# A change to a kernel

A Trainium2 kernel in Tile. Each change is traced through the code before it is run; then its result is given, and at the end why.

## The inputs

From the reference program:

~~~python
D_MODEL = 1024
BATCH = 1
SEQ = 1024
DEPTH = 2
DEC_BATCH = 8
DEC_SEQ = 4
PAST_LEN = 1024
PAGE_SIZE = 128
HEAD_DIM = 64
SB_HEADS = 8
SB_WIDTH = SB_HEADS * HEAD_DIM
SB_BIAS_INIT = -6.0
LRU_WIDTH = D_MODEL // 2
LRU_BLOCKS = 8
LRU_BLOCK_W = LRU_WIDTH // LRU_BLOCKS
CONV_W = 4
RGLRU_C = 8.0
DIL_HEADS = D_MODEL // HEAD_DIM
DIL_WIDTH = DIL_HEADS * HEAD_DIM
DIL_PAIRS = ((128, 1), (512, 4), (2048, 16))
DIL_MAX_WINDOW = 2048
D_FF = 4 * D_MODEL
REL_BUCKETS = 32
REL_MAX_DIST = 2048
Q_BLOCK = 128
NORM_EPS = 1e-6
N_EVEN = (DEPTH + 1) // 2
N_ODD = DEPTH // 2
AB_IN_WIDTH = 3 * SB_WIDTH + 2 * LRU_WIDTH
kernel_name = 'hybrid_sb_rglru_dilated_decode_step'
~~~

The reference program's inputs, by name, type and shape:

~~~text
x_prompt: float32 [1, 1024, 1024]
x_sample: float32 [8, 4, 1024]
cache_sb_k: float32 [1, 80, 128, 8, 64]
cache_sb_v: float32 [1, 80, 128, 8, 64]
state_conv: float32 [1, 8, 3, 512]
state_lru: float32 [1, 8, 512]
cache_dil_k: float32 [1, 8, 1024, 16, 64]
cache_dil_v: float32 [1, 8, 1024, 16, 64]
page_table: int32 [8, 8]
rel_bias: float32 [32, 16]
norm_mix: float32 [2, 1024]
norm_ffn: float32 [2, 1024]
norm_final: float32 [1024]
w_in_ab: float32 [1, 1024, 2560]
sb_bias: float32 [1, 8]
conv_w: float32 [1, 4, 512]
conv_b: float32 [1, 512]
lru_wa: float32 [1, 8, 64, 64]
lru_ba: float32 [1, 512]
lru_wx: float32 [1, 8, 64, 64]
lru_bx: float32 [1, 512]
lru_lambda: float32 [1, 512]
w_out_ab: float32 [1, 1024, 1024]
w_in_c: float32 [1, 1024, 3072]
w_out_c: float32 [1, 1024, 1024]
w_ff1: float32 [2, 1024, 4096]
w_ff2: float32 [2, 4096, 1024]
~~~

## The kernel

This version passes the check below. Parts that the changes do not touch are left out, as marked.

~~~python
# ... lines 1 to 4 stand in the diff
import concourse.bass as bass
import concourse.tile as tile
from concourse import mybir
F = mybir.dt.float32
R = mybir.dt.float32r
I32 = mybir.dt.int32
AF = mybir.ActivationFunctionType
OP = mybir.AluOpType
PSUM = bass.MemoryType.PSUM
DRAM = bass.MemoryType.DRAM
D = 1024
SEQ = 1024
NS = 32
NT = SEQ + NS
CW = NT // 3
HD = 64
# ... lines 21 to 32 left out
class Later:
    def __init__(self, fn, args):
        self.fn, self.args = fn, args
    def run(self):
        fn, self.fn = self.fn, None
        if fn:
            fn(*self.args)
class Trunk:
    def __init__(self, tc, ins, outs):
        self.tc = tc
        self.nc = tc.nc
        self.pe = 0
        self.due = []
        self.pause0 = (0, 0, 0)
        self.nws = 12
        self.cost = (123.5, 212, 101.4)
        self.ahead = 5
# ... lines 50 to 56 stand in the diff
        self.wraw = 8000
        self.pause = (5000, 10000, 4000, 5000, 8000)
        self.i = ins
        self.o = outs
        self.n = 0
        self.nmm = 2
    def passed(self, n):
        self.pe += n
        while self.due and self.due[0][0] <= self.pe:
            heappop(self.due)[2].run()
    def mm(self, out, w, x, start, stop):
        self.nc.tensor.matmul(out, w, x, start=start, stop=stop)
        n = int(np.prod(x.shape[1:]))
        self.passed(n if x.dtype == R else 4 * n)
    def tr(self, out, x, ident):
        self.nc.tensor.transpose(out, x, ident)
        self.passed(2 * x.shape[0])
    def after(self, cols, fn, *args):
        t = Later(fn, args)
        self.n += 1
        heappush(self.due, (self.pe + cols, self.n, t))
        return t
    def settle(self):
        while self.due:
            heappop(self.due)[2].run()
    def nm(self, s):
        self.n += 1
        return f"{s}_{self.n}"
    def pool(self, name, bufs=1, space=None, side=None):
        kw = {} if space is None else {"space": space}
        if side is not None:
            kw["side"] = side
        if space is None:
            kw["reuse_waits"] = "tile"
        return self.tc.tile_pool(name=name, bufs=bufs, **kw)
    def ps(self, shape, tag, bufs):
        return self.psum.tile(shape, F, name=self.nm(tag), tag=tag, bufs=bufs)
    def mm_ps(self, shape):
        return self.ps(shape, "mm", self.nmm)
    def qk_ps(self, shape):
        return self.ps(shape, "tr", 4)
    def tr_ps(self, shape):
        return self.ps(shape, "tr", 4)
    def sz_ps(self, shape):
        return self.ps(shape, "sz", 1)
# ... lines 102 to 108 stand in the diff
        kb = h.shape[1]
        for c in (slice(0, kb // 2), slice(kb // 2, kb)):
            self.nc.scalar.activation(h[:, c], s[:, c], AF.Copy)
        self.nc.gpsimd.tensor_sub(l, s, f32(h))
    def weights(self, src, kb, cols, split=None):
        w = self.load_w(src, kb, cols)
        self.split_w(*w)
        return w[1:]
    def mm3(self, ps, terms):
        n = len(terms)
        for i, (wh, wl, xh, xl) in enumerate(terms):
            mm = self.mm
            mm(ps, wh, xh, start=i == 0, stop=False)
            mm(ps, wh, xl, start=False, stop=False)
# ... lines 123 to 133 stand in the diff
        return xh, xl
    def norm_block(self, k, h, g, st):
        nc = self.nc
        if k == 0:
            st["acc"] = self.hp.tile([128, NT], F, name=self.nm("acc"), tag="acc", bufs=1)
            st["xh"], st["xl"] = self.new_x()
            nc.scalar.activation(st["acc"], h, AF.Square)
        else:
            sq = self.hp.tile([128, NT], F, name=self.nm("sq"), tag="sq", bufs=1)
            nc.scalar.activation(sq, h, AF.Square)
            nc.gpsimd.tensor_add(st["acc"], st["acc"], sq)
        xh, xl = st["xh"][k], st["xl"][k]
        nc.scalar.activation(xh, h, AF.Copy, scale=g[:, k:k + 1])
        nc.vector.scalar_tensor_tensor(xl, h, g[:, k:k + 1], f32(xh), op0=OP.mult, op1=OP.subtract)
    def norm_finish(self, st):
        nc = self.nc
# ... lines 150 to 156 left out
        rstd = self.rp.tile([128, NT], F, name=self.nm("rstd"), tag="rstd", bufs=1)
# ... lines 158 to 167 left out
    def rsqrt9(self, ps):
        nc = self.nc
        m = self.sm.tile([128, 9], F, name=self.nm("ms"), tag="ms", bufs=2)
        r = self.sm.tile([128, 9], F, name=self.nm("rs"), tag="rs", bufs=2)
        t = self.sm.tile([128, 9], F, name=self.nm("rt"), tag="rt", bufs=2)
        nc.vector.memset(m, 1.0)
        nc.vector.tensor_scalar(m[:, :8], ps[:, :8], 1.0 / D, EPS, op0=OP.mult, op1=OP.add)
        nc.vector.tensor_scalar(m[:NS, 8:9], ps[:NS, 8:9], 1.0 / D, EPS, op0=OP.mult, op1=OP.add)
        nc.scalar.activation(t, m, AF.Sqrt)
        nc.vector.reciprocal(r, t)
        nc.vector.tensor_mul(t, r, r)
        nc.vector.tensor_mul(t, t, m)
        nc.vector.tensor_scalar(t, t, -0.5, 1.5, op0=OP.mult, op1=OP.add)
        nc.vector.tensor_mul(r, r, t)
        return r
    def run(self):
        tc, nc = self.tc, self.nc
        with ExitStack() as es:
            self.cp = es.enter_context(self.pool("cst"))
# ... lines 187 to 192 stand in the diff
            self.hs = [self.dp.tile([8, 128, NT], F, name=f"hs{l}") for l in range(2)]
            self.mix = [self.dp.tile([8, 128, NT], F, name=f"mix{l}") for l in range(2)]
            with self.pool("h0") as hp:
                self.hp = hp
                st = self.load_x(self.hs[0])
            st = self.layer0(st, st["rstd"])
            self.bias_vec()
            self.layer1(st, st["rstd"])
    def consts(self):
        nc, cp = self.nc, self.cp
        self.ident = cp.tile([128, 128], F, name="ident")
        nc.sync.dma_start(self.ident, self.i["c_id"])
        self.ones = cp.tile([128, 2], F, name="ones")
        nc.vector.memset(self.ones, 1.0)
        self.pk = cp.tile([128, PKW], F, name="pk")
        nc.sync.dma_start(self.pk, self.i["c_pack"])
# ... lines 209 to 227 left out
    def load_x(self, hs):
        nc, hp = self.nc, self.hp
        xt = []
        xs = hp.tile([NS, D], F, name="xs")
        for t in range(8):
            x = hp.tile([128, D], F, name=f"xt{t}")
            nc.sync.dma_start(x, self.i["x_prompt"][0, t * 128:(t + 1) * 128, :])
            xt.append(x)
            if t == 0:
                gr = hp.tile([8, D], F, name="grow")
# ... lines 238 to 240 left out
                vr = hp.tile([40, LRU], F, name="vrow")
# ... lines 242 to 257 left out
        h = [hp.tile([128, NT], F, name=f"h{k}") for k in range(8)]
        for half in range(2):
# ... lines 260 to 269 left out
            if half == 0:
# ... lines 271 to 273 left out
                for k in range(8):
                    nc.vector.tensor_copy(h[k][:, SEQ:], p[:, k, :])
        for k in range(8):
            self.norm_block(k, h[k], self.g[:, 0], st)
            nc.sync.dma_start(hs[k], h[k])
        st["rstd"] = self.norm_finish(st)
        return st
    def project(self, st, w, evac):
        wh, wl = w
        for c in range(3):
            s = slice(c * CW, (c + 1) * CW)
            ps = self.mm_ps([128, CW])
            yield from self.mm3(ps, [(wh[:, k], wl[:, k], st["xh"][k][:, s], st["xl"][k][:, s]) for k in range(8)])
            evac(ps, s)
            yield 0, 0
    def lru_phase(self, st, rstd):
# ... lines 290 to 292 left out
        with self.pool("lru") as lp:
            def T(tag, bufs=2, dtype=F, shape=(128, NT)):
                return lp.tile(list(shape), dtype, name=self.nm(tag), tag=tag, bufs=bufs)
            bd = []
            for nme in ("lru_wa", "lru_wx"):
                for f in range(4):
# ... lines 299 to 302 left out
                    bd.append(t)
            lam = V[:, :, 39]
            sp = T("sp", 1, shape=(128, 6, 4))
            ab, s_, z, z2, p, sp4 = (sp[:, j] for j in range(6))
# ... lines 307 to 320 left out
            for f in range(4):
                xr, g = T("xr", 2), T("g", 2)
                for dst, col in ((xr, 3 * 512 + f * 128), (g, 4 * 512 + f * 128)):
                    w = self.weights(win[:, :, col:col + 128], 8, 128)
# ... lines 325 to 336 left out
    def lru_block(self, f, xr, g, bd, sp4, oc, T):
# ... lines 338 to 340 left out
        xrs = xr[:, SEQ:].rearrange("p (b t) -> p b t", t=4)
# ... lines 342 to 346 left out
        xcs = xc[:, SEQ:].rearrange("p (b t) -> p b t", t=4)
        for j in (2, 1, 0):
            d = 3 - j
            nc.vector.scalar_tensor_tensor(xc[:, d:SEQ], xr[:, :SEQ - d], cw[j], xc[:, d:SEQ],
                                           op0=OP.mult, op1=OP.add)
            nc.vector.scalar_tensor_tensor(xcs, xp[:, :, j:j + 4], cw[j], xcs, op0=OP.mult, op1=OP.add)
        nc.gpsimd.tensor_copy(oc[:, f, 0:3], xr[:, SEQ - 3:SEQ])
        nc.gpsimd.tensor_copy(oc[:, f, 3:27].rearrange("p (b j) -> p b j", j=3), xrs[:, :, 1:4])
        u, ig = T("u"), T("ig")
        for dst, m, bc in ((u, bd[f], 37), (ig, bd[4 + f], 38)):
            for c in range(3):
                s = slice(c * CW, (c + 1) * CW)
# ... lines 359 to 375 left out
        a0 = a[:, SEQ:].rearrange("p (b t) -> p b t", t=4)[:, :, 0]
        y0 = y[:, SEQ:].rearrange("p (b t) -> p b t", t=4)[:, :, 0]
# ... lines 378 to 383 left out
        nc.gpsimd.tensor_copy(oc[:, f, 27:28], h[:, SEQ - 1:SEQ])
        nc.gpsimd.tensor_copy(oc[:, f, 28:36], h[:, SEQ:].rearrange("p (b t) -> p b t", t=4)[:, :, 3])
# ... lines 386 to 392 left out
        nc.sync.dma_start(self.mix[0][4 + f], q)
    def projections(self, st, rstd, win, width, pairs, T):
        nc = self.nc
        units = [(pp, nme, j * width + p * 128) for p, pp in enumerate(pairs)
                 for j, nme in enumerate(("q32", "k32", "v32"))]
        def load(u):
            w = self.load_w(win[:, :, units[u][2]:units[u][2] + 128], 8, 128)
            return w, self.after(14000, self.split_w, *w)
        nxt = load(0)
        for u, (pp, nme, _) in enumerate(units):
            (_, *w), ready = nxt
            ready.run()
            if u + 1 < len(units):
                nxt = load(u + 1)
            def ev(ps, s):
                if s.start == 0:
                    pp[nme] = T(nme)
                if nme == "q32":
# ... lines 411 to 413 left out
            yield from self.project(st, w, ev)
            if nme == "v32":
                yield None
    def split_pair(self, pp, T, rev):
        nc = self.nc
        q, k, v = pp["q32"], pp["k32"], pp["v32"]
        qa, qb = (T(n, dtype=R, shape=(128, SEQ)) for n in ("qa", "qb"))
        ql = T("ql", dtype=R, shape=(128, SEQ))
        ka, kb = (T(n, dtype=R, shape=(128, SEQ)) for n in ("ka", "kb"))
# ... lines 423 to 436 left out
        for f, o, e in ((split_q, 0, a), (split_k, 0, c), (split_q, 0, b), (split_k, 0, d),
                        (split_q, 512, a), (split_q, 512, b), (split_k, 512, c), (split_k, 512, d)):
            pp["split"].append(self.after(t, f, o, *e))
            t += 2000
        pp.update(qa=qa, qb=qb, ql=ql, ka=ka, kb=kb)
        N = slice(SEQ, NT)
# ... lines 443 to 445 left out
        pp["split_s"] = [self.after(0, split_s, pp[n + "sh"], pp[n + "sl"], src) for n, src in (("q", q), ("k", k))]
    def kv_out(self, pp, T, p, nme, dst, dss):
        nc = self.nc
        cs = slice(p * 128, (p + 1) * 128)
        if nme == "v32":
            pp["vlo"] = []
            v2 = pp["v2"] = T("v2", dtype=R, shape=(128, 8, 2, 2, HD))
        src = pp[nme]
        for hf in range(2):
# ... lines 455 to 460 left out
            self.after(2500, nc.sync.dma_start, dst[:, hf * 4:hf * 4 + 4, cs], o)
            if nme == "v32":
# ... lines 463 to 465 left out
                pp["vlo"].append(self.after(2500, nc.gpsimd.tensor_sub, v2[:, hf * 4:hf * 4 + 4, :, 1, :], ov, f32(vh)))
            yield 0, 0
        ps = self.tr_ps([NS, 128])
        self.tr(ps, src[:, SEQ:], self.ident)
        o = T("u", shape=(NS, 128))
        nc.scalar.activation(o, ps, AF.Copy)
        self.after(1500, nc.sync.dma_start, dss[:, cs], o)
        if nme == "v32":
            nc.scalar.activation(pp["vsh"], ps, AF.Copy)
            pp["vlo"].append(self.after(1500, nc.vector.tensor_sub, pp["vsl"], o, f32(pp["vsh"])))
        yield 0, 0
    def qk_mm(self, ps, pp, h, i, c0, c1):
        for t in pp["split"]:
            t.run()
        qs = slice(i * 128, (i + 1) * 128)
        q, k = (pp["qa"], pp["ka"]) if h == 0 else (pp["qb"], pp["kb"])
        r = slice(h * 64, h * 64 + 64)
        self.mm(ps[:, :c1 - c0], q[:, qs], k[:, c0:c1], start=True, stop=False)
        self.mm(ps[:, :c1 - c0], pp["ql"][r, qs], k[r, c0:c1], start=False, stop=True)
    def transposed(self, T, g, kp, w, rev):
# ... lines 486 to 494 left out
        hi = T("u", dtype=R, shape=(128, 512)).rearrange("p (a b) -> p a b", a=2)
        lo = T("u", dtype=R, shape=(128, 512)).rearrange("p (a b) -> p a b", a=2)
        if diag:
            parts = [lambda t: t[:, 0, :], lambda t: t[:, 1, 128:]]
        else:
            parts = [lambda t: t.rearrange("p a b -> p (a b)")]
        lows = []
        for f in parts:
# ... lines 503 to 508 left out
            lows.append((dl, src, f32(dh)))
# ... lines 510 to 512 left out
        return hi, lo, self.after(600, low)
    def weighted(self, p, pp, T, done, h, g, kp, hi, lo, ready):
        nc = self.nc
        ready.run()
        for t in pp["vlo"]:
            t.run()
# ... lines 519 to 522 left out
        for kk in range(2):
            kb = 2 * kp + kk
            c0 = 128 if kp == g and kk == 1 else 0
            vw = pp["v2"][:, kb, h].rearrange("p x d -> p (x d)")
            self.mm(pv[:, c0:], vw, hi[:, kk, c0:], start=kb == 0, stop=False)
            self.mm(pv[:, c0:], vw, lo[:, kk, c0:], start=False, stop=kb == 2 * g + 1)
        if kp == g:
            o = T("o", shape=(64, 256), bufs=2)
            nc.scalar.activation(o, pv[64:128, :], AF.Copy)
            def out():
                nc.vector.tensor_add(o, pv[0:64, :], o)
                self.after(1000, done, p, slice(h * 64, h * 64 + 64), slice(g * 256, (g + 1) * 256), o)
            self.after(1000, out)
    def s_tile(self, T, i):
        return T("sa", shape=(128, 768), bufs=2) if i // 2 % 2 == 0 else T("sb", shape=(128, 1024), bufs=2)
    def sb_scores(self, pp, T, h, hg, i):
# ... lines 539 to 541 left out
        s, f = self.s_tile(T, i), T("f", bufs=2, shape=(128, SEQ))
        for c0 in range(0, n, 512):
            c1 = min(n, c0 + 512)
            ps = self.qk_ps([128, 512])
            self.qk_mm(ps, pp, h, i, c0, c1)
            nc.scalar.activation(f[:, c0:c1], ps[:, :c1 - c0], AF.Sigmoid, bias=neg, scale=-1.0)
            nc.scalar.activation(s[:, c0:c1], ps[:, :c1 - c0], AF.Sigmoid, bias=pos)
        def rest():
            nc.gpsimd.tensor_mul(s[:, n - 128:n], s[:, n - 128:n], self.tri)
            nc.vector.tensor_tensor_scan(f[:, :n][:, ::-1], f[:, :n][:, ::-1],
                                         self.ms[:, SEQ - n:][:, ::-1], 1.0, OP.mult, OP.max)
            (nc.gpsimd if i % 2 else nc.vector).tensor_mul(s[:, :n - 1], s[:, :n - 1], f[:, 1:n])
        return s, self.after(2500, rest)
    def interleave(self, *gens):
        live = [[g, n, 0.0, 0.0] for g, n in gens]
        while live:
            ready = [e for e in live if e[3] <= self.pe] or [min(live, key=lambda e: e[3])]
            e = min(ready, key=lambda e: e[2] / e[1])
            c0 = self.pe
            c = next(e[0], None)
            if c is None:
# ... lines 563 to 566 left out
            e[2] += self.pe - c0
# ... lines 568 to 571 left out
    def heads(self, pairs, q_step, k_step, v_step, T, rev, done, lag):
        late = []
        def flush(n):
            while len(late) > n:
                late.pop(0)()
                yield 0, 0
        def group(p, pp, h, g, w):
            for kp in range(g + 1):
                for t in w:
                    t[1].run()
                part = self.transposed(T, g, kp, [t[0] for t in w], rev)
                yield 700, 0
                late.append(partial(self.weighted, p, pp, T, done, h, g, kp, *part))
                yield from flush(lag)
        self.pv, self.npv = self.pv_ps([128, 2, 256]), 0
        pend = None
        for p, pp in enumerate(pairs):
            if p == 0:
                yield from k_step(p, pp)
            yield from flush(0)
            yield from v_step(p, pp)
            for h in range(2):
                for g in range(4):
                    w = []
                    for i in (2 * g, 2 * g + 1):
                        w.append(q_step(p, pp, h, i))
                        yield 800 + 300 * i, 0
                    if h == 1 and g == 3 and p + 1 < len(pairs):
                        yield None
                        yield from k_step(p + 1, pairs[p + 1])
                    if pend:
                        yield from group(*pend)
                    pend = (p, pp, h, g, w)
            yield from group(*pend)
            pend = None
        yield from flush(0)
    def layer0(self, st, rstd):
        nc = self.nc
# ... lines 610 to 616 stand in the diff
            smp = {n: TS(n, dtype=R, shape=(128, 4, NS)) for n in ("qsh", "qsl", "ksh", "ksl")}
            smp.update({n: TS(n, dtype=R, shape=(NS, 512)) for n in ("vsh", "vsl")})
            ats = TS("ats", shape=(128, 4, NS))
            with self.pool("pair0") as pool:
                def T(tag, bufs=1, dtype=F, shape=(128, NT)):
                    if tag == "u":
                        bufs = 18
                    po = qkv if tag in ("q32", "k32", "v32") else pool
                    return po.tile(list(shape), dtype, name=self.nm(tag), tag=tag, bufs=bufs)
                self.ms = T("ms", shape=(128, SEQ))
                self.tri = T("tri", shape=(128, 128))
                nc.gpsimd.memset(self.ms, 0.0)
                nc.sync.dma_start(self.ms[:, SEQ - 128:], self.i["c_mask"])
                nc.vector.tensor_scalar(self.tri, self.ms[:, SEQ - 128:], -1.0, 1.0, op0=OP.mult, op1=OP.add)
                pps = []
                for p in range(4):
                    pp = {n: smp[n][:, p] for n in ("qsh", "qsl", "ksh", "ksl")}
# ... lines 634 to 660 stand in the diff
                def load_lru(k):
                    a, b, raw = (x(t, d) for t, d in (("xh", R), ("xl", R), (("xh", "xl")[k % 2], F)))
                    ops[0][k], ops[1][k] = a, b
                    nc.sync.dma_start(raw, self.mix[0][k])
                    wait = self.wraw + 4000 * (k - 4)
                    return [self.after(wait, nc.scalar.activation, a, raw, AF.Copy),
                            self.after(wait + 3000, (nc.vector if k % 2 else nc.gpsimd).tensor_sub, b, raw, f32(a))]
                att = self.heads(pps, lambda p, pp, h, i: self.sb_scores(pp, T, h, 2 * p + h, i),
                                 k_step, v_step, T, False, done, 2)
                proj = self.projections(st, rstd, win, 512, pps, T)
                with self.manual():
                    self.interleave((proj, 1))
                    for p in range(4):
                        self.split_pair(pps[p], T, False)
                        if p < 3:
# ... lines 676 to 690 stand in the diff
            t = self.hr.tile([128, NT], F, name=self.nm("h"), tag="h", bufs=8)
# ... lines 692 to 698 stand in the diff
        per = 2 if n <= 4 else 1
# ... lines 700 to 715 stand in the diff
                ready.run()
                if m + per < 8:
# ... lines 718 to 728 stand in the diff
        self.nc.vector.tensor_sub(lo, src, f32(hi))
    def add_to(self, h, m):
        def ev(ps, s):
            self.nc.vector.tensor_add(h[m][:, s], ps, h[m][:, s])
        return ev
    def contract(self, w, ms, ks, xh, xl, h):
        wh, wl = w
        for j, m in enumerate(ms):
            ev = self.add_to(h, m)
            cs = slice(j * 128, (j + 1) * 128)
            for c in range(3):
                s = slice(c * CW, (c + 1) * CW)
                ps = self.mm_ps([128, CW])
                yield from self.mm3(ps, [(wh[:, q, cs], wl[:, q, cs], xh[k][:, s], xl[k][:, s])
# ... lines 743 to 765 stand in the diff
            w1 = self.i["w_ff1"][l].rearrange("(k p) f -> p k f", p=128)
            w2 = self.i["w_ff2"][l].rearrange("(f p) d -> p f d", p=128)
            nx = {}
            fin = None
            for g in range(8):
                th = [hp.tile([128, NT], R, name=self.nm("th"), tag="th", bufs=6) for _ in range(4)]
                tl = [hp.tile([128, NT], R, name=self.nm("tl"), tag="tl", bufs=6) for _ in range(4)]
                for f in range(4):
                    c0 = (g * 4 + f) * 128
                    w = self.weights(w1[:, :, c0:c0 + 128], 8, 128, split="pool")
                    def ev(ps, s, f=f):
                        t = hp.tile([128, CW], F, name=self.nm("t"), tag="t", bufs=3)
                        q = hp.tile([128, CW], F, name=self.nm("t2"), tag="t2", bufs=3)
                        nc.vector.scalar_tensor_tensor(t, ps, 0.0, rstd[:, s], op0=OP.max, op1=OP.mult)
                        nc.scalar.activation(q, t, AF.Square)
                        nc.scalar.activation(th[f][:, s], q, AF.Copy)
# ... lines 782 to 786 left out
                for m2 in range(4):
                    w = self.weights(w2[:, g * 4:g * 4 + 4, m2 * 256:(m2 + 1) * 256], 4, 256, split="pool")
                    for _ in self.contract(w, (2 * m2, 2 * m2 + 1), range(4), th, tl, h):
                        pass
                    if g == 7:
                        for m in (2 * m2, 2 * m2 + 1):
                            if l == 0:
                                self.norm_block(m, h[m], self.g[:, 1], nx)
                                nc.sync.dma_start(self.hs[1][m], h[m])
# ... lines 796 to 802 left out
    def final_start(self):
        nc = self.nc
        y = [self.xp.tile([128, D], F, name=self.nm("yt"), tag="xh", bufs=8) for _ in range(8)]
        y.append(self.xp.tile([128, D], F, name=self.nm("yt"), tag="xl", bufs=8))
# ... lines 807 to 823 left out
    def final_end(self, fin):
# ... lines 825 to 828 left out
        for t in range(9):
            n = 128 if t < 8 else NS
            sq = self.xp.tile([128, D], F, name=self.nm("ysq"), tag="xl", bufs=8)
            v = self.sm.tile([128, 4], F, name=self.nm("yv"), tag="yv", bufs=3)
# ... lines 833 to 843 left out
    def sb_samples(self, smp, pp, ats, T, x, load):
# ... lines 845 to 848 left out
        def u(dtype=R, shape=(128, 512)):
# ... lines 850 to 852 left out
        def fetch():
            if pages:
# ... lines 855 to 862 left out
                here.append(t)
        for _ in range(self.ahead):
            fetch()
        for t in pp["split_s"]:
            t.run()
        qb = [x(t, R, (128, 3, 288)) for t in ("xh", "xl", "xl")]
        def queries(j):
# ... lines 870 to 872 left out
            for h2 in range(2):
                r = slice(h2 * 64, h2 * 64 + 64)
# ... lines 875 to 878 left out
        built = [self.after(6000 * j, queries, j) for j in range(3)]
        def ktr():
# ... lines 881 to 887 left out
            return kh, kl, self.after(1300, nc.vector.tensor_sub, kl, pf, f32(kh))
        nv = 0
        def vsplit():
# ... lines 891 to 895 left out
            e = nc.gpsimd if nv % self.vp == 1 else nc.vector
            return vh, vl, self.after(1300, e.tensor_sub, vl, t, f32(vh))
# ... lines 898 to 903 left out
        def score(b, kb, kh, kl, ready):
# ... lines 905 to 909 left out
            built[b // 3].run()
            ready.run()
            c = kb % 4 * 128
            for fb in range(4):
                lw = qb[b // 3][:, b % 3, fb * 64:(fb + 1) * 64]
                f = slice(fb * 128, (fb + 1) * 128)
                self.mm(z[:, c:c + 128], lw, kh[:, f], start=fb == 0, stop=False)
                self.mm(z[:, c:c + 128], lw, kl[:, f], start=False, stop=fb == 3)
            if kb % 4 == 3:
                t = u(F, (32, 512))
                nc.scalar.activation(t, z[32:64], AF.Copy)
                rows = slice(b % 4 * 32, b % 4 * 32 + 32)
                nc.vector.tensor_add(zt[b // 4][rows, kb * 128 - 384:kb * 128 + 128], z[0:32], t)
        def weights(half):
            zn = turn([64, 4, NS])
            for b in range(half * 4, half * 4 + 4):
                for fb in range(4):
                    lw = qb[b // 3][:, b % 3, fb * 64:(fb + 1) * 64]
                    self.mm(zn[:, b % 4], lw, smp["ksh"][:, fb], start=fb == 0, stop=False)
                    self.mm(zn[:, b % 4], lw, smp["ksl"][:, fb], start=False, stop=fb == 3)
            t = u(F, (32, 4, NS))
            s, f = zt[half], x("xl")
            nc.scalar.activation(t, zn[32:64], AF.Copy)
            for bl in range(4):
                nc.vector.tensor_add(s[bl * 32:bl * 32 + 32, SEQ:], zn[0:32, bl], t[:, bl])
            nc.scalar.activation(f, s, AF.Sigmoid, bias=self.sbr[:, 1:2], scale=-1.0)
            nc.scalar.activation(s, s, AF.Sigmoid, bias=self.sbr[:, 0:1])
            def rest():
                nc.vector.tensor_mul(s[:, SEQ:], s[:, SEQ:], self.svalid[half])
                nc.vector.tensor_max(f[:, SEQ:], f[:, SEQ:], self.smask[half])
                nc.vector.tensor_tensor_scan(f[:, ::-1], f[:, ::-1], self.zero.to_broadcast([128, NT]), 1.0,
                                             OP.mult, OP.max)
                nc.vector.tensor_mul(s[:, :NT - 1], s[:, :NT - 1], f[:, 1:])
            return self.after(4000, rest)
        def spread(half, ready):
            ready.run()
            ws = [x(t, R, (128, 4, 4, 64)) for t in ("xh", "xl")]
            ws.append(T("wn", dtype=R, shape=(NS, 1, 4, 64), bufs=2))
            lows = []
            for j in range(3):
# ... lines 950 to 957 left out
                lows.append(self.after(1300, nc.vector.tensor_sub, lo, src, f32(hi)))
                yield 0, 0
            return ws, lows
        def join(b, o):
# ... lines 962 to 969 left out
            self.after(self.wjoin, rest)
        yield 0, 4000
        late, ready, ws = [], [None] * 2, [None] * 2
        for n in range(64 + self.lag0):
            if n < 64:
                late.append((n // 8, n % 8, *ktr()))
                fetch()
            if n >= self.lag0:
# ... lines 978 to 980 left out
                if b % 4 == 3 and kb == 7:
                    ready[b // 4] = weights(b // 4)
            if n == 32 + self.lag0 + self.nws:
                ws[0] = yield from spread(0, ready[0])
            yield 0, self.pause0[0]
        while len(pp.get("vlo", ())) < 3:
            yield 0, 2000
        for t in pp["vlo"]:
            t.run()
        vt = []
        for _ in range(self.lagv):
            vt.append(vsplit())
            fetch()
        yield 0, self.pause0[1]
        for b in range(8):
            half = b // 4
            o = turn([64, 512])
            for kb in range(9):
                m = 128 if kb < 8 else NS
                if kb < 8:
                    vh, vl, rd = vt.pop(0)
                    rd.run()
                    if b * 8 + kb + self.lagv < 64:
                        vt.append(vsplit())
# ... lines 1005 to 1008 left out
                lows[kb // 4].run()
# ... lines 1010 to 1014 left out
                if b * 9 + kb == self.nws:
                    ws[1] = yield from spread(1, ready[1])
            join(b, o)
            if b in (2, 3, 5):
                load((2, 3, 5).index(b), 5000)
            yield 0, self.pause0[2]
    def bias_vec(self):
        nc = self.nc
        self.tv = self.dp.tile([DLH, NV], F, name="tv")
        with self.pool("bias") as bp:
            oh = bp.tile([33, NV], F, name="oh")
            nc.sync.dma_start(oh, self.i["c_oneh"])
            rb = bp.tile([33, DLH], F, name="rb")
            nc.sync.dma_start(rb[0:32], self.i["rel_bias"])
            nc.vector.memset(rb[32:33], 1.0)
            o = bp.tile([DLH, NV], F, name="tvs")
            for c0 in range(0, NV, 512):
                c1 = min(NV, c0 + 512)
                ps = self.qk_ps([DLH, 512])
                self.mm(ps[:, :c1 - c0], rb, oh[:, c0:c1], start=True, stop=True)
                nc.vector.tensor_copy(o[:, c0:c1], ps[:, :c1 - c0])
            nc.sync.dma_start(self.tv, o)
    def layer1(self, st, rstd):
        nc = self.nc
# ... lines 1039 to 1045 stand in the diff
                return pool.tile(list(shape), dtype, name=self.nm(tag), tag=tag, bufs=bufs)
            def small(pp):
                for n in ("qsh", "qsl", "ksh", "ksl"):
                    pp[n] = T(n, dtype=R, shape=(128, NS))
                for n in ("vsh", "vsl"):
                    pp[n] = T(n, dtype=R, shape=(NS, 128))
            pps = [{} for _ in range(8)]
            def k_step(p, pp):
                return self.kv_out(pp, T, p, "k32", ko, kos)
            def v_step(p, pp):
                return self.kv_out(pp, T, p, "v32", vo, vos)
            ops = [[None] * 8 for _ in range(2)]
            def load(k):
                raw = self.xp.tile([128, NT], F, name=self.nm("raw"), tag=("xh", "xl")[k % 2], bufs=8)
                a, b = (self.xp.tile([128, NT], R, name=self.nm("x"), tag=t, bufs=8) for t in ("xh", "xl"))
                for x, t in zip(ops, (a, b)):
                    x[k] = t
                nc.sync.dma_start(raw, self.mix[1][k])
                w = 10000 + 4000 * min(k, 5)
                return (self.after(w, nc.scalar.activation, a, raw, AF.Copy),
                        self.after(w + 3000, (nc.vector if k % 2 else nc.gpsimd).tensor_sub, b, raw, f32(a)))
            def done(p, r, c, o):
                if p < 7:
                    nc.sync.dma_start(self.mix[1][p][r, c], o)
                else:
                    for x in range(2):
                        if ops[x][7] is None:
                            ops[x][7] = self.xp.tile([128, NT], R, name=self.nm("x"), tag=("xh", "xl")[x], bufs=8)
                    self.split(ops, 7, r, c, o)
                if p == 6 and r.start == 64 and c.stop == SEQ:
                    load(6)
            att = self.heads(pps, lambda p, pp, h, i: self.dl_scores(pp, T, h, 2 * p + h, i),
                             k_step, v_step, T, True, done, 2)
            proj = self.projections(st, rstd, win, 1024, pps, T)
            smp = self.dl_samples(pps, T)
            self.tt = {}
            with self.manual():
                self.load_bias(T, 0)
                self.interleave((proj, 1))
                for p in range(8):
                    small(pps[p])
                    self.split_pair(pps[p], T, True)
                    gens = [(att, 103.5 if p else 83.5), (smp, 1e9)]
# ... lines 1089 to 1101 stand in the diff
            nc.vector.tensor_scalar(mx[:, 2:3], mx[:, 0:1], mx[:, 1:2], -1.0, op0=OP.max, op1=OP.mult)
        else:
            nc.vector.tensor_scalar_mul(mx[:, 2:3], mx[:, 0:1], -1.0)
        def power():
            nc.scalar.activation(L[:, :n], L[:, :n], AF.Exp, bias=mx[:, 2:3], accum_out=mx[:, 3:4])
        def scale():
            first.run()
            nc.vector.reciprocal(mx[:, 0:1], mx[:, 3:4])
            nc.vector.tensor_scalar_mul(L[:, :n], L[:, :n], mx[:, 0:1])
        first = self.after(3000, power)
        return self.after(4500 + 2 * n, scale)
    def dl_scores(self, pp, T, h, hg, i):
        nc = self.nc
        tt = self.tt[hg]
        n = (i + 1) * 128
        s = self.s_tile(T, i)
        mx = T("mx", bufs=4, shape=(128, 4))
        for j, c0 in enumerate(range(0, n, 512)):
            c1 = min(n, c0 + 512)
            ps = self.qk_ps([128, 512])
            self.qk_mm(ps, pp, h, i, c0, c1)
            x = 896 - 128 * i
            nc.vector.tensor_tensor_reduce(s[:, c0:c1], ps[:, :c1 - c0], tt[:, x + c0:x + c1], 1.0, NEG * 2,
# ... lines 1125 to 1128 left out
    def load_bias(self, T, hg):
        if hg < DLH:
            tt = self.tt[hg] = T("tt", shape=(128, SEQ), bufs=2)
            self.nc.sync.dma_start(tt, bass.AP(tensor=self.tv[:].tensor, offset=self.tv[:].offset + hg * NV + 4,
                                               ap=[[1, 128], [1, SEQ]]))
    def dl_samples(self, pairs, T):
        nc = self.nc
        kc, vc = (self.i[n][0].rearrange("b r h d -> b r (h d)") for n in ("cache_dil_k", "cache_dil_v"))
        qb = T("zq", dtype=R, shape=(128, 8 * 132))
        qall = T("qall", dtype=R, shape=(128, 128))
# ... lines 1139 to 1152 left out
        def loads():
            for p in range(len(pairs)):
                cs = slice(p * 128, (p + 1) * 128)
# ... lines 1156 to 1162 left out
        def fetch():
            f = next(todo, None)
            if f:
                here.append(f[0](*f[1:]))
        def ktr():
# ... lines 1168 to 1171 left out
            kh, kl = (T("u", dtype=R, shape=(128, 512)) for _ in range(2))
            pf = ps.rearrange("p a b -> p (a b)")
            nc.scalar.activation(kh, pf, AF.Copy)
            return kh, kl, self.after(1300, nc.vector.tensor_sub, kl, pf, f32(kh))
        def vsplit(t):
            v = t.rearrange("p a b -> p (a b)")
            vh, vl = (T("u", dtype=R, shape=(128, 512)) for _ in range(2))
            nc.scalar.activation(vh, v, AF.Copy)
            return vh, vl, self.after(1300, nc.gpsimd.tensor_sub, vl, v, f32(vh))
        for _ in range(4):
            fetch()
        for p, pp in enumerate(pairs):
            cs = slice(p * 128, (p + 1) * 128)
            for t in pp["split_s"]:
                t.run()
            for h2 in range(2):
                r = slice(h2 * 64, h2 * 64 + 64)
# ... lines 1189 to 1202 left out
            for b in range(9):
                kt = ktr() if b < 8 else None
                if late:
                    lw = qb[:, (b - 1) * 128:b * 128]
                    late[2].run()
# ... lines 1208 to 1221 left out
            for b0 in (0, 4, 8):
                kt = ktr() if b0 < 8 else None
                if late:
                    late[2].run()
                    for b in range(b0 - 4, b0):
                        lw = qb[:, b * 128:(b + 1) * 128]
                        j = slice(b % 4 * 128, b % 4 * 128 + 128)
# ... lines 1229 to 1247 left out
            ready.run()
            nb = vsplit(vb)
            ws = T("wst", dtype=R, shape=(128, 6, 8, 16))
# ... lines 1251 to 1255 left out
            def split_w(wh, wl, src):
                nc.scalar.activation(wh, src, AF.Copy)
                return self.after(1000, nc.vector.tensor_sub, wl, src, f32(wh))
            wready = []
            for sl, m in ((slice(0, 5), 128), (slice(5, 6), NS)):
                for h2 in range(2):
                    src = ps[:m, sl, h2 * 32:(h2 + 1) * 32].rearrange("p k (b t) -> p k b t", b=8)
                    wready.append(split_w(*(wv[:m, sl, :, x, h2 * 4:h2 * 4 + 4] for x in range(2)), src))
            yield 0, self.pause[2]
            for t in wready + pp["vlo"]:
                t.run()
# ... lines 1267 to 1270 left out
            for b in range(8):
                if b % 4 == 0:
                    o = self.sz_ps([16, 4, 128])
                    nb[2].run()
                    bh, bl, _ = nb
                vh, vl, ready = nv
                ready.run()
                if b < 7:
                    nv = vsplit(here.pop(0))
                for kb in range(6):
                    m = 128 if kb < 5 else NS
                    x = (kb if kb < 4 else b % 4) * 128
                    c = slice(x, x + 128)
# ... lines 1284 to 1296 left out
                if b == 6 and p < 7:
                    vb = strided(vc, 0, slice(cs.start + 128, cs.stop + 128))
# ... lines 1299 to 1304 left out
            if p < 7:
                self.after(1000, nc.sync.dma_start, self.mix[1][p][:, SEQ:], ats)
# ... lines 1307 to 1336 left out
_INS = ["x_prompt", "x_sample", "cache_sb_k", "cache_sb_v", "state_conv", "state_lru", "cache_dil_k", "cache_dil_v",
        "page_table", "rel_bias", "norm_mix", "norm_ffn", "norm_final", "w_in_ab", "sb_bias", "conv_w", "conv_b",
        "lru_wa", "lru_ba", "lru_wx", "lru_bx", "lru_lambda", "w_out_ab", "w_in_c", "w_out_c", "w_ff1", "w_ff2"]
# ... lines 1340 to 1342 left out
def kernel(**inputs):
    import concourse.bacc as bacc
    from concourse.bass_utils import run_bass_kernel_spmd
# ... lines 1346 to 1353 left out
    with tile.TileContext(nc) as tc:
        Trunk(tc, ins, outs).run()
    r = run_bass_kernel_spmd(nc, [arrays], core_ids=[0])
    return tuple(r.results[0][f"out_{j}_dram"] for j in range(len(_OUTS)))
~~~

## The check

Each version is built for the chip and then run in the instruction-level simulator with its race detector on. The run must end, and the outputs must be finite and agree with the reference within bounds. A version can fail by a data race, a semaphore race, a deadlock, NaN or inf, wrong values, a read of memory that it has not written, or a refusal by the build. The simulator fills memory that was never written with NaN and refuses most reads of bytes that still belong to an earlier tile. Tile gives a tile its slot at its first write; tiles of one tag take their slots in the order in which the code first writes them, while other ready work may be reordered; a deadlock over slots is found when the kernel is built.

## Change 1, to the kernel above

~~~diff
--- before.py
+++ after.py
@@ -1,4 +1,4 @@
-from contextlib import ExitStack, contextmanager
+from contextlib import ExitStack
 from functools import partial
 from heapq import heappop, heappush
 import numpy as np
@@ -50,7 +50,7 @@
         self.grain = 1
         self.lag0 = 2
         self.lag1 = 2
-        self.vp = 2
+        self.vp = 100
         self.wjoin = 5000
         self.lagv = 2
         self.wait0 = 20000
@@ -102,7 +102,7 @@
     def pv_ps(self, shape):
         return self.ps(shape, "pv", 1)
     def load_w(self, src, kb, cols):
-        s, h, l = (self.wp.tile([128, kb, cols], d, name=self.nm("w"), tag="w", bufs=self.nw) for d in (F, R, R))
+        s, h, l = (self.wp.tile([128, kb, cols], d, name=self.nm("w"), tag="w", bufs=5) for d in (F, R, R))
         self.nc.sync.dma_start(s, src)
         return s, h, l
     def split_w(self, s, h, l):
@@ -123,11 +123,6 @@
             mm(ps, wl, xh, start=False, stop=i == n - 1)
             if i % self.grain == self.grain - 1 and i < n - 1:
                 yield 0, 0
-    @contextmanager
-    def ring(self, n):
-        with self.pool(self.nm("wgt")) as self.wp:
-            self.nw = n
-            yield
     def new_x(self):
         xh = [self.xp.tile([128, NT], R, name=self.nm("xh"), tag="xh", bufs=8) for _ in range(8)]
         xl = [self.xp.tile([128, NT], R, name=self.nm("xl"), tag="xl", bufs=8) for _ in range(8)]
@@ -187,6 +182,7 @@
             self.sm = es.enter_context(self.pool("small"))
             self.rp = es.enter_context(self.pool("rstd"))
             self.xp = es.enter_context(self.pool("xsp"))
+            self.wp = es.enter_context(self.pool("wgt"))
             self.dp = es.enter_context(self.pool("scr", space=DRAM))
             self.psum = es.enter_context(self.pool("psum", space=PSUM))
             self.consts()
@@ -610,7 +606,7 @@
         win = self.i["w_in_ab"][0].rearrange("(k p) f -> p k f", p=128)
         ko, vo = (self.o[j].rearrange("a b (n p) h d -> p (a b n) (h d)", p=128) for j in (2, 3))
         kos, vos = (self.o[j].rearrange("a b t h d -> (a b t) (h d)") for j in (4, 5))
-        with self.pool("smp0") as sp, self.ring(5), self.pool("qkv0") as qkv:
+        with self.pool("smp0") as sp, self.pool("qkv0") as qkv:
             self.lru_phase(st, rstd)
             def TS(tag, bufs=1, dtype=F, shape=(128, NT)):
                 return sp.tile(list(shape), dtype, name=self.nm(tag), tag=tag, bufs=bufs)
@@ -634,27 +630,33 @@
                     pp.update({n: smp[n][:, p * 128:(p + 1) * 128] for n in ("vsh", "vsl")})
                     pps.append(pp)
                 ops = [[None] * 8 for _ in range(2)]
-                parts = [0] * 4
+                parts, last = [0] * 4, []
                 def k_step(p, pp):
                     return self.kv_out(pp, T, p, "k32", ko, kos)
                 def v_step(p, pp):
                     return self.kv_out(pp, T, p, "v32", vo, vos)
                 def done(p, r, c, o):
-                    nc.sync.dma_start(self.mix[0][p][r, c], o)
+                    if p < 3:
+                        nc.sync.dma_start(self.mix[0][p][r, c], o)
+                    else:
+                        if not last:
+                            last.append(T("v32"))
+                        nc.sync.dma_start(last[0][r, c], o)
                     parts[p] += 1
                 def x(tag, dtype=F, shape=(128, NT)):
                     return self.xp.tile(list(shape), dtype, name=self.nm("x"), tag=tag, bufs=8)
                 def load(k, wait=0):
-                    n = NT if k > 3 else SEQ
-                    assert k > 3 or parts[k] == 8
+                    assert parts[k] == 8
                     a, b = (x(t, R) for t in ("xh", "xl"))
                     ops[0][k], ops[1][k] = a, b
                     r = []
                     e = nc.vector if k % 2 else nc.gpsimd
-                    for c0 in range(0, n, 512):
-                        c = slice(c0, min(n, c0 + 512))
-                        raw = T("u", shape=(128, 512))[:, :c.stop - c0]
-                        nc.sync.dma_start(raw, self.mix[0][k][:, c])
+                    for c in (slice(0, 512), slice(512, SEQ)):
+                        if k < 3:
+                            raw = T("u", shape=(128, 512))
+                            nc.sync.dma_start(raw, self.mix[0][k][:, c])
+                        else:
+                            raw = last[0][:, c]
                         r += [self.after(wait, nc.scalar.activation, a[:, c], raw, AF.Copy),
                               self.after(wait + 2000, e.tensor_sub, b[:, c], raw, f32(a[:, c]))]
                     return r
@@ -676,15 +678,16 @@
                             self.interleave((att, 103.5 if p else 83.5), (proj, 76))
                     sample = self.sb_samples(smp, pps[3], ats, T, x, load)
                     early = self.early_out(0, self.i["w_out_ab"][0], ops, range(4, 8),
-                                           load_lru, self.wait0, pps[3], T)
+                                           load_lru, self.wait0, ("q32", "k32"), pps[3], T)
                     self.interleave((att, self.cost[0]), (sample, self.cost[1]), (early, self.cost[2]))
                     self.settle()
+                    first = self.out_w(self.i["w_out_ab"][0], range(4), 0)
                     load(3)
                     self.settle()
             for k in range(4):
                 self.split(ops, k, slice(0, 128), slice(SEQ, NT), ats[:, k])
         with self.pool("hres0", side="right") as self.hr:
-            return self.finish_layer(0, ops, self.i["w_out_ab"][0], range(4), None)
+            return self.finish_layer(0, ops, self.i["w_out_ab"][0], range(4), first)
     def reload_h(self, l):
         h = []
         for k in range(8):
@@ -692,7 +695,7 @@
             self.nc.sync.dma_start(t, self.hs[l][k])
             h.append(t)
         return h
-    def early_out(self, l, wsrc, ops, ks, operand, wait, pp, T):
+    def early_out(self, l, wsrc, ops, ks, operand, wait, tags, pp, T):
         nc = self.nc
         wout = wsrc.rearrange("(k p) f -> p k f", p=128)
         n = len(ks)
@@ -700,16 +703,20 @@
         def load(m):
             w = self.load_w(wout[:, ks[0]:ks[0] + n, m * 128:(m + per) * 128], n, per * 128)
             return w, self.after(14000 * per if m else wait - 6000, self.split_w, *w)
+        hm = {}
         def resid(m):
-            h = T(("q32", "k32", "v32")[m % 3])
-            nc.sync.dma_start(h, self.hs[l][m])
-            return h
+            if m < 8:
+                hm[m] = T(tags[m % len(tags)])
+                nc.sync.dma_start(hm[m], self.hs[l][m])
+        def store(m):
+            nc.sync.dma_start(self.hs[l][m], hm[m])
         split = [t for k in ks for t in operand(k)]
         nxt = load(0)
         yield 0, wait
         for t in split:
             t.run()
-        h = resid(0)
+        resid(0)
+        got = None
         for m in range(8):
             if m % per == 0:
                 (_, *w), ready = nxt
@@ -718,11 +725,12 @@
                     nxt = load(m + per)
             while m == 1 and len(pp.get("vlo", ())) < 3:
                 yield 0, 2000
-            nh = resid(m + 1) if m < 7 else None
+            if got:
+                got.run()
+            got = self.after(0 if len(tags) > 2 else 3500, resid, m + 1)
             c = slice(m % per * 128, m % per * 128 + 128)
-            yield from self.contract([t[:, :, c] for t in w], (0,), ks, *ops, [h])
-            self.after(2500, nc.sync.dma_start, self.hs[l][m], h)
-            h = nh
+            yield from self.contract([t[:, :, c] for t in w], (0,), ks, *ops, [hm[m]])
+            self.after(2500, store, m)
     def split(self, ops, k, r, c, src):
         hi, lo = ops[0][k][r, c], ops[1][k][r, c]
         self.nc.scalar.activation(hi, src, AF.Copy)
@@ -743,23 +751,25 @@
                                          for q, k in enumerate(ks)])
                 ev(ps, s)
                 yield 0, 0
-    def finish_layer(self, l, ops, wsrc, ks, h):
-        nc = self.nc
+    def out_w(self, wsrc, ks, m):
+        n = len(ks)
         wout = wsrc.rearrange("(k p) f -> p k f", p=128)
+        return self.weights(wout[:, ks[0]:ks[0] + n, m * 128:m * 128 + 1024 // n], n, 1024 // n)
+    def finish_layer(self, l, ops, wsrc, ks, w):
+        nc = self.nc
         ah, al = ops
         ks = list(ks)
-        nk = len(ks)
-        per = 1024 // (nk * 128)
+        per = 8 // len(ks)
         g2 = self.g[:, 2 + l]
         st = {}
-        with self.ring(6), self.pool(f"mlp{l}") as hp:
+        h = self.reload_h(l)
+        with self.pool(f"mlp{l}") as hp:
             self.hp = hp
             for m0 in range(0, 8, per):
-                w = self.weights(wout[:, ks[0]:ks[0] + nk, m0 * 128:(m0 + per) * 128], nk, per * 128)
-                if h is None:
-                    h = self.reload_h(l)
                 for _ in self.contract(w, range(m0, m0 + per), ks, ah, al, h):
                     pass
+                if m0 + per < 8:
+                    w = self.out_w(wsrc, ks, m0 + per)
                 for m in range(m0, m0 + per):
                     self.norm_block(m, h[m], g2, st)
             rstd = self.norm_finish(st)
@@ -1039,7 +1049,7 @@
         win = self.i["w_in_c"][0].rearrange("(k p) f -> p k f", p=128)
         ko, vo = (self.o[j].rearrange("a b (n p) h d -> p (a b n) (h d)", p=128) for j in (10, 11))
         kos, vos = (self.o[j].rearrange("a b t h d -> (a b t) (h d)") for j in (12, 13))
-        with self.ring(5), self.pool("pair1") as pool:
+        with self.pool("pair1") as pool:
             def T(tag, bufs=1, dtype=F, shape=(128, NT)):
                 if tag == "u":
                     bufs = 17
@@ -1089,13 +1099,15 @@
                     if p < 7:
                         gens.append((proj, 76))
                     else:
-                        gens.append((self.early_out(1, self.i["w_out_c"][0], ops, range(6), load, 20000, pps[7], T), 152))
+                        gens.append((self.early_out(1, self.i["w_out_c"][0], ops, range(6), load, 20000,
+                                                    ("q32", "k32", "v32"), pps[7], T), 152))
                     self.interleave(*gens)
                 self.interleave((att, 1))
                 self.settle()
+                first = self.out_w(self.i["w_out_c"][0], (6, 7), 0)
             self.split(ops, 7, slice(0, 128), slice(SEQ, NT), pps[7]["ats"])
         with self.pool("hres1", side="right") as self.hr:
-            self.finish_layer(1, ops, self.i["w_out_c"][0], (6, 7), None)
+            self.finish_layer(1, ops, self.i["w_out_c"][0], (6, 7), first)
     def softmax(self, L, n, mx, m2):
         nc = self.nc
         if m2:
~~~

### Trace

1. Hunks, in order.
- The import drops `contextmanager`.
- `vp` goes from 2 to 100, an engine choice in `vsplit`.
- `load_w` uses `bufs=5`; `ring` and `self.nw` go.
- `self.wp` becomes one pool opened in `run`, above `xsp`.
- `layer0` loses `ring(5)`.
- `done` for p=3 writes an SBUF tile `last[0]` of tag `v32` instead of DRAM `mix[0][3]`; `load(3)` reads it.
- `early_out` takes `tags`; residual tiles live in `hm`; `resid` and `store` are deferred.
- `out_w` is new, and `first` is loaded before the pair pool closes.
- `finish_layer` receives `w`, reloads h first, and loads the next weights after each contract.
- `layer1` gets matching edits.

2. Names. `ring` and `self.nw` have no remaining use in the printed lines. `manual()` is defined in unprinted lines, so whether it needs `contextmanager` cannot be read; no printed decorator other than `ring`'s used it. `nws` is a different attribute. `wsrc`, `ks` and `m` of `out_w` are all passed by the callers.

3. Weight shapes. For layer 0, `out_w(..., range(4), 0)` has n=4 and width 1024//4=256: a [128,4,256] tile, 4096 bytes per partition. `per = 8 // 4` = 2, so contract takes m=0,1 with `cs` 0:128 and 128:256. The last trip has m0=6, columns 1536//2... corrected: m*128 = 768 to 1024, in range. For layer 1, n=2 gives width 512 and per=4: m0=0 and 4, columns 512 to 1024 on the last trip. `wout[:, 6:8]` matches ks (6,7). `split_w` halves kb: 4 into 2+2, 2 into 1+1. The `if m0 + per < 8` guard stops a load past the end.

4. Can five slots of tag `w` jam? Write order in `early_out`, layer 0 (per=2): s0, h0, l0 fill three slots. `ready.run()` comes before `nxt = load(m + per)`, so s1 comes after l0. s1 and h1 take the other two slots; l1 takes the one s0 left, and s0 was last read by the first split. The middle trip (m=4) needs s, h, l beside the live h, l of m=2: h, l go free once the m=2,3 contracts run, and all of those are traced before the next split is forced. `first` comes after `settle`, when the m=6,7 contracts are traced; it waits only on earlier work. In `finish_layer` one live h, l pair plus one s, h, l is five at most. The MLP loop calls `weights` synchronously, with the same count. Six was depth, not need.

5. Does anything else write tag `w` between a deferred split and its load? In the last phase `proj` has yielded None four times (one before the loop, one each for p=0..2) and is not resumed, so `early_out` alone uses the ring. Closed.

6. Space. `wgt` now sits under `h0`. Printed h0 tiles: xs and eight xt 36864, grow 4096, vrow 2048, h 8×4224=33792, acc and sq 8448: 85248 bytes. With xsp 67584, rstd 4224 and wgt 20480 that is 177536, against about 208 KiB usable by the Trainium skill's SBUF page. The pair0 phase, unchanged in size, is printed at above 200000 beside the same constants, so these are small. The MLP phase loses one 4096-byte slot. No growth near the limit is shown.

7. `last[0]`. `T("v32")` comes from `qkv` with one slot, held by pair 3's `v32`. Its readers are the transposes in `v_step(3)`, traced before any `weighted` for p=3 because `heads` runs `yield from v_step(p, pp)` first; the low splits read `u` tiles. So the first DMA into `last[0]` waits only on earlier instructions. No later `v32` tile exists in layer 0, since tags are `("q32", "k32")`. With `v32` still among the tags the two would have fought over the slot; the tuple excludes that.

8. Is `last[0]` fully written before `load(3)`? Writers: r is 0:64 or 64:128, c is 256 wide for g=0..3, eight DMAs covering 128×1024. `self.settle()` drains every deferred `done`, then `assert parts[k] == 8` holds at k=3. `load(3)` reads 0:512 and 512:1024 only; columns 1024:1056 of `last[0]`, never written, are not read. The operand's sample columns come from `ats` by `split`. Completion of the DMAs is a tile dependency, which Tile turns into waits. ScalarE and VectorE reading fp32 SBUF is legal. `qkv` is still open at that point.

9. `load` with k 0..2: calls come from b=2,3,5 of the samples' second half. `parts` counts 8 per pair, and pair 2 ends by `yield from flush(0)` before `v_step(3)`. The removed k>3 branch is served by `load_lru`.

10. Residual ring, layer 0, two slots. m=0: `resid(0)` fills q32; `resid(1)` is due 3500 later and fills k32. After the contract, `store(0)` is due at end+2500. m=1: `got.run()` is a no-op if already run; `resid(2)` is due at start+3500, and start is not before that end. Store 0 therefore is traced before the DMA that reuses q32. Could `got.run()` at m=2 pull `resid(2)` ahead of it? The contract of m=1 passes 3 chunks × 12 matmuls × 352 = 12672 columns, so both have fired. Last trip: `resid(8)` fails `m < 8`, and `store(7)` runs in `settle`. `hm[m]` is bound before each contract, because `got.run()` precedes it.

11. Layer 1, three tags, delay 0. At m=2, `resid(3)` takes q32; `store(0)` was due 2500 after m=0, and m=1 passes 3×18×352 = 19008 columns. `resid(2)` takes v32 at m=1, queued after the `vlo` loop has seen three entries. k32 for m=1 is now taken no earlier than in the old order, where `nh = resid(m + 1)` ran on the spot.

12. `finish_layer`. `reload_h` reads `hs[l]` after every store was traced; DRAM tile tracking orders it. `hres` opens after the pair pool closes, and `first` lives in the outer `wgt`, so closing pair0 or smp0 does not release it. In layer 0 `norm_block(4)` asks for new xh, xl slots whose old owners are read by later contracts: can the next weights get stuck behind that? `out_w` is now traced before the norm blocks, and this part is outside `manual`, so ready work may pass it. Each release depends only on contracts, which need w and PSUM, not the new x tiles.

13. `vp=100`: `nv % 100 == 1` sends one split to GpSimd, the rest to VectorE. Both engines already took this operand.

14. Weighing. No certain fault was found. The riskiest new access is `raw = last[0][:, c]`, closed by the `settle()` before `load(3)` and by `yield from v_step(p, pp)` ordering the old `v32` readers first. Next is q32 reuse, closed by 2500 against 3500. What remains is unprinted use of `contextmanager` and unprinted constants. The forecast is that the version will pass.

Verdict before the run: it passes the check (chance of passing: 86 in 100).

### Result

The version passed the check.

## Why change 1 passed

A near version deadlocked:

~~~text
DeadlockException: Deadlock detected!
Tile v32_5517_24129 (needed by I-24130, InstDMACopy from kernel.py::710) is waiting for a slot of tag 'v32' of pool 'pair1' (bufs=1); all of that tag's slots are held by v32_5328_23612.
If the tiles on a line above must be live at the same time, raise bufs= for their tag or give some of them another tag.
  line 1366, in kernel: with tile.TileContext(nc) as tc:
~~~

From that version to this one:

~~~diff
--- before.py
+++ after.py
@@ -717,5 +717,5 @@
             t.run()
         resid(0)
-        got = [self.after(0, resid, m) for m in range(1, len(tags))]
+        got = None
         for m in range(8):
             if m % per == 0:
@@ -724,12 +724,12 @@
                 if m + per < 8:
                     nxt = load(m + per)
-            while m == len(tags) - 2 and len(pp.get("vlo", ())) < 3:
+            while m == 1 and len(pp.get("vlo", ())) < 3:
                 yield 0, 2000
-            if m:
-                got[m - 1].run()
+            if got:
+                got.run()
+            got = self.after(0 if len(tags) > 2 else 3500, resid, m + 1)
             c = slice(m % per * 128, m % per * 128 + 128)
             yield from self.contract([t[:, :, c] for t in w], (0,), ks, *ops, [hm[m]])
             self.after(2500, store, m)
-            got.append(self.after(3500, resid, m + len(tags)))
     def split(self, ops, k, r, c, src):
         hi, lo = ops[0][k][r, c], ops[1][k][r, c]
~~~

The place most easily broken is layer 1's single `v32` slot. `early_out` with `("q32", "k32", "v32")` reuses it for `resid(2)` while `att` is still working on pair 7.

The old `v32` is read by `v_step`, through `kv_out`. The third `vlo` entry is appended only after `self.tr(ps, src[:, SEQ:], self.ident)`, the last printed read. Here `got = self.after(0 if len(tags) > 2 else 3500, resid, m + 1)` stands after `while m == 1 and len(pp.get("vlo", ())) < 3`, so `resid(2)` is traced after those reads.

The near version queued `resid` for m=1 and m=2 with delay 0 before the loop. With three tags its wait also came at m=1, too late. Its message shows that: `v32_5517_24129`, needed by DMA `I-24130`, waits in `pair1` for a slot held by `v32_5328_23612`. The unread uses are likely pair 7's `v_step`; the message does not name them.

The deciding rule comes from code and message: in the ordered section, a write on an ordered engine that reuses a one-slot tag must be traced after the old tile's last reader if that reader depends on work queued behind the write. The older kernel kept this with `nh = resid(m + 1)` after the same loop. In layer 0, `("q32", "k32")` leaves `v32` to `last[0]`, taken after `v_step(3)`.

On a chip. No chip run of this version is shown, and a pass in the simulator leaves that open.

The trace in hindsight. Step 11 decided it: `resid(2)` is "queued after the `vlo` loop has seen three entries", exactly what the near version lacked. The recounts agree: 3×12×352 = 12672, 3×18×352 = 19008, and 177536 bytes for the `h0` phase. Step 14 ranked `last[0]` above this slot, though the near run failed at `v32` in `pair1`.

Step 2 left `manual()` open because its lines are left out; the pass settles that the import can go. Step 6 cites the pair0 total without adding it; the build settles that it fits. Step 13 leans on the unprinted count of `nv`. Step 11's `k32` reuse has only the 20000 wait and trace order behind it; the pass covers this schedule.

To carry over. When tile requests are moved ahead or deferred in an ordered section, find for each one-slot tag the last traced reader of the old tile and check that the guard precedes the moved request, not just its use, for every tag list passed in.
